# Two hybrid attention and feed-forward layers with top-k key selection

A Trainium2 kernel in raw Bass, and a series of changes to it. Each change is traced through the code, then its result is given.

The kernel runs two attention layers, each followed by a convolutional gated feed-forward layer, on 512 tokens held transposed in `xT`. Weights stream through two slots of `raw`; `w_hi` takes a rounded copy, `w_lo` the remainder, and `product3` sums three matmuls to recover precision. In the first layer `topk_round` builds a `mask` over keys, `scores` writes query-key products into the PSUM banks of `score_bank`, and `logits` adds bias and finds each row's maximum. Every engine has its own instruction stream, and hand-written semaphores such as `l_ok`, `keep_ok`, `w_lo_done` and `f_done` order all buffers and banks.

## The inputs

The reference program's inputs, by name, type and shape:

~~~text
x: float32 [1, 512, 1024]
norm_mix: float32 [2, 1024]
norm_ffn: float32 [2, 1024]
t5_bias: float32 [32, 16]
a_w_in: float32 [1, 1024, 3656]
a_q_norm: float32 [1, 64]
a_k_norm: float32 [1, 64]
a_kidx_norm: float32 [1, 64]
a_w_out: float32 [1, 1024, 1024]
b_w_down: float32 [1, 1024, 416]
b_q_a_norm: float32 [1, 256]
b_kv_a_norm: float32 [1, 128]
b_w_uq: float32 [1, 256, 1536]
b_w_ukv: float32 [1, 128, 2048]
b_q_norm: float32 [1, 96]
b_k_norm: float32 [1, 96]
b_w_out: float32 [1, 1024, 1024]
c_w_in: float32 [0, 1024, 3072]
c_q_norm: float32 [0, 64]
c_k_norm: float32 [0, 64]
c_rel_bias: float32 [0, 16, 192]
c_w_out: float32 [0, 1024, 1024]
f_w_up: float32 [2, 1024, 5632]
f_conv_w: float32 [2, 3, 5632]
f_conv_b: float32 [2, 5632]
f_w_down: float32 [2, 2816, 1024]
~~~

## The kernel

This version passes the check below. Parts that the changes do not touch are left out, as marked.

~~~python
from contextlib import ExitStack
import numpy as np
import concourse.bass as bass
from concourse import mybir
F32 = mybir.dt.float32
F32R = mybir.dt.float32r
BF16 = mybir.dt.bfloat16
ALU = mybir.AluOpType
ACT = mybir.ActivationFunctionType
AX = mybir.AxisListType.X
P = 128
S = 512
D = 1024
KD = D // P
T = S // P
CHUNK = 64
EPS = 1e-6
NEG = -1e30
SCORE_OUT = -3.0e38
SCORE_TAKEN = -3.3e38
SCORE_CUT = -3.2e38
BIG = 3.0e38
H = 16
DH = 64
PAIRS = H // 2
H_IDX = 8
D_IDX = 64
ROT = 32
HALF = ROT // 2
TOPK = min(256, S // 4)
A_QI = 3 * D
A_KI = A_QI + H_IDX * D_IDX
A_SMALL = D_IDX + H_IDX
A_IN = A_KI + A_SMALL
Q_LORA = 256
KV_LORA = 128
B_DOWN = Q_LORA + KV_LORA + ROT
DB = DH + ROT
QW = H * DB
FF = 2816
FT = FF // P
CT = 2 * FT
UP_STEPS = FT // 2
SLOT = 2048
BLOCK_N = [128 * (b + 1) for b in range(T)]
ROW = sum(BLOCK_N)
UNITS = 3 * PAIRS
U_PARTS = (((1, 0, 256), (0, 256, 128)), ((2, 0, 384),), ((3, 0, 512),))
U_COLS = (384, 384, 512)
U_MASK = (0, 384, 768)
MASK_AT = {1: 0, 0: 256, 2: 384, 3: 768}
MIX_AT = (((1, 0), (1, 1), (0, 0)), ((2, 0), (2, 1), (2, 2)), ((3, 0), (3, 1), (3, 2), (3, 3)))
V_KIDX = 36 + 4 * 2 * CT
V_LAT = V_KIDX + D_IDX + 2 * ROT
V_COLS = V_LAT + Q_LORA + KV_LORA
C_COLS = P + 2 * T * HALF
SUMS_BANK = (4, 0, 4, 0)
AHEAD = 5
G_MIX, G_FFN = 0, 16
G_AQ, G_AK, G_BQ, G_BK = 32, 33, 34, 35
G_COLS = 36
U_A = 0
U_AOUT = U_A + 16
U_UP = [U_AOUT + KD, 0]
U_DOWN = [U_UP[0] + 2 * UP_STEPS, 0]
U_B = U_DOWN[0] + FT
U_BOUT = U_B + 6
U_UP[1] = U_BOUT + KD
U_DOWN[1] = U_UP[1] + 2 * UP_STEPS
U_END = U_DOWN[1] + FT
A_CHUNKS = [(A_KI, A_SMALL, "ki"), (A_QI, 512, "qi"), (0, 512, "q"), (512, 512, "q"),
            (D, 512, "k"), (D + 512, 512, "k"), (2 * D, 512, "v"), (2 * D + 512, 512, "v")]
ROUNDS = TOPK // 8
POOL_LO = (U_A + 6, U_A + 16)
TOPK_BEFORE = {3: 4, 4: 8, 5: 8, 6: 9}
TOPK_AMONG = {3: 4, 4: 5, 5: 5, 6: 5}
QI_FROM = 1
assert sum(TOPK_BEFORE.values()) + sum(TOPK_AMONG.values()) == 3 * ROUNDS
ORDER = {0: tuple(range(KD)), 1: (4, 5, 6, 7, 0, 1, 2, 3), 2: (2, 3, 0, 1, 4, 5, 6, 7),
         3: (4, 5, 6, 7, 0, 1, 2, 3), 4: tuple(range(KD))}
def token_tiles(kind):
    return range(QI_FROM if kind == "qi" else 0, T)
def rows_done(c, t):
    return T * (c - 1) + t + 1 - QI_FROM
# ... lines 85 to 98 left out
def score_bank(u, e):
    return 2 * (u % 2) + e
def turn_bank(u, e):
    return 4 + (2 * u + e) % 3
def out_by_scalar(u, e):
    return u % 3 == 2 and e == 1
def outs_before(u, e):
    i, j = u // 3, u % 3
    return i + 1 if out_by_scalar(u, e) else 5 * i + 2 * j + e + 1
class Chain:
    def __init__(self, eng, sem):
        self.eng, self.sem, self.count = eng, sem, 0
    def then_wait(self, ins):
        self.count += 1
        ins.then_inc(self.sem, 1)
        self.eng.wait_ge(self.sem, self.count)
def hybrid_layers_kernel(nc, xt, vectors, t5_bias, a_in_wide, a_in_small, a_w_out, b_w_down, b_w_uq,
                         b_w_ukv, b_w_out, f_up, f_w_down, constants, bucket_of, out):
    bias_rows = nc.dram_tensor("bias_rows", [H, 640], F32, kind="Internal").ap()
    bias_tiles = nc.dram_tensor("bias_tiles", [H, P, S], F32, kind="Internal").ap()
    with ExitStack() as ctx:
        def sb(name, shape, dt=F32, scope=ctx):
            return scope.enter_context(nc.sbuf_tensor(name, shape, dt))
        def sem(name):
            return ctx.enter_context(nc.semaphore(name))
# ... lines 124 to 192 left out
        ps = ctx.enter_context(nc.psum_tensor("ps", [P, 8, 512], F32))
# ... lines 194 to 204 left out
        ki_sq = a_tmp[:, 3200:3264]
        ki_feat = a_sq[0:A_SMALL, :]
        ki_raw = act[:, 21, 0:T * A_SMALL].rearrange("p (t n) -> p t n", t=T)
        qi_tmp = a_tmp[:, 3264:3520].rearrange("p (j n) -> p j n", j=2)
        bucket = v[0:32, 0, 0:640]
        t5 = v[0:32, 1, 0:H]
        bias_mask = act[:, 16:19].rearrange("p a n -> p (a n)")
        bias_sb = act[0:H, 22:24].rearrange("p a n -> p (a n)")[:, 0:640]
        lat = act[:, 0:4, 0:B_DOWN]
        b_scr = act[:, 4, 0:Q_LORA]
        SC_AT = {1: 0, 2: 256, 3: 640}
        w_raw = [sem("w_raw0"), sem("w_raw1")]
        w_first, w_first_hi, w_first_lo = sem("w_first"), sem("w_first_hi"), sem("w_first_lo")
# ... lines 218 to 262 left out
        p_ok = [sem(f"p_ok{n}") for n in range(2)]
        t_ok = [sem(f"t_ok{n}") for n in range(2)]
        pt_act = [sem(f"pt_act{n}") for n in range(2)]
        pt_dve = [sem(f"pt_dve{n}") for n in range(2)]
        o_ok = [sem(f"o_ok{n}") for n in range(2)]
        o_out = [sem(f"o_out{n}") for n in range(2)]
        masked = sem("masked")
        toep_in = [[sem(f"toep_in{p}{e}") for e in range(2)] for p in range(2)]
        r_hi = [sem(f"r_hi{n}") for n in range(4)]
        r_lo = [sem(f"r_lo{n}") for n in range(4)]
        r_used = [sem(f"r_used{n}") for n in range(4)]
        r_done = [sem(f"r_done{n}") for n in range(4)]
        f_done = [sem(f"f_done{n}") for n in range(2)]
# ... lines 276 to 305 left out
        def _(sp):
            def load(u, src, dst=None, k=None):
                s = u % 2 if k is None else k
                if not isinstance(u, int) or u >= 2:
                    sp.wait_ge(w_lo_done, u - 1)
                sp.dma_start(dst if dst is not None else raw[:, s, :], src).then_inc(w_raw[s], 16)
            sp.dma_start(gain, vectors[:, 0:G_COLS]).then_inc(v_in, 16)
            sp.dma_start(xT[:, 0:2, :], xt[:, 0:2, :]).then_inc(x_in[0], 16)
            for s in range(2):
                load(U_A + s, a_in_small[s], raw[:, s, 0:4 * A_SMALL])
            sp.dma_start(bucket, bucket_of).then_inc(b_in, 16)
            sp.dma_start(t5, t5_bias).then_inc(b_in, 16)
            for j in range(1, 4):
                sp.dma_start(xT[:, 2 * j:2 * j + 2, :], xt[:, 2 * j:2 * j + 2, :]).then_inc(x_in[j], 16)
            sp.wait_ge(w_lo_done, U_A + 1)
            sp.dma_start(raw[:, 0, 0:D], a_in_wide[0, 0, :, 0:D]).then_inc(w_first, 16)
            sp.dma_start(raw[:, 0, D:SLOT], a_in_wide[0, 0, :, D:SLOT]).then_inc(w_raw[0], 16)
            sp.dma_start(vec[:, G_COLS:V_COLS], vectors[:, G_COLS:V_COLS]).then_inc(c_in, 16)
            sp.dma_start(con[:], constants).then_inc(c_in, 16)
            load(U_A + 3, a_in_wide[0, 1])
            for c in range(2, len(A_CHUNKS)):
                for s in range(2):
                    load(U_A + 2 * c + s, a_in_wide[c - 1, s])
                if c == 2:
                    sp.wait_ge(rows_sb, 2)
                    sp.dma_start(bias_rows, bias_sb).then_inc(bias_out, 16)
                if c == 3:
                    sp.wait_ge(bias_out, 16)
                    sp.dma_start(bias_tiles, bass.AP(bias_rows.tensor, P - 1, [[640, H], [-1, P], [1, S]]))\
                      .then_inc(bias_out, 16)
            for k in range(2):
                load(U_AOUT + k, a_out_v[k], raw[:, k, 0:D])
            def load_toep(i, e):
                sp.dma_start(toep[i % 2][e][:, :], bias_tiles[2 * i + e]).then_inc(toep_in[i % 2][e], 16)
            sp.wait_ge(bias_out, 32)
            sp.wait_ge(pa_half, len(A_CHUNKS))
            load_toep(0, 0)
            load_toep(0, 1)
            load_toep(1, 0)
            sp.wait_ge(pa_done, rows_done(len(A_CHUNKS) - 1, T - 1))
            load_toep(1, 1)
            for i in range(2, PAIRS):
                for e in range(2):
                    sp.wait_ge(l_ok[0], 6 * (i - 2) + 5 + e)
                    load_toep(i, e)
            for k in range(2, KD):
                load(U_AOUT + k, a_out_v[k], raw[:, k % 2, 0:D])
            def load_ffn(l):
                with sp.Fori(0, UP_STEPS) as i:
                    for s in range(2):
                        load(U_UP[l] + 2 * i + s, f_up[l, i, s], raw[:, s, :], s)
                with sp.Fori(0, FT // 2) as i:
                    for s in range(2):
                        load(U_DOWN[l] + 2 * i + s, down_v[l][2 * i + s], raw[:, s, 0:D], s)
# ... lines 360 to 370 left out
            for k in range(KD):
                sp.wait_ge(x_new[4], k + 1)
                sp.dma_start(out[:, k, :], xT[:, k, :]).then_inc(out_sem, 16)
            sp.wait_ge(out_sem, 16 * KD)
# ... lines 375 to 397 left out
            def tables_of(t, lead):
                return (cos[:, t, :].unsqueeze(1).to_broadcast([P, lead, HALF]),
                        sin[:, t, :].unsqueeze(1).to_broadcast([P, lead, HALF]))
# ... lines 401 to 450 left out
        def _(sc):
            chain = Chain(sc, act_seq)
            def hi(u, free=None, n=None, k=None):
                s = u % 2 if k is None else k
                n = unit_words(u) if n is None else n
                sc.wait_ge(w_raw[s], 8 * (u - s) + 16)
                if free is not None:
                    sc.wait_ge(*free)
                sc.activation(w_hi[:, s, 0:n], raw[:, s, 0:n], ACT.Copy).then_inc(w_hi_done, 1)
            def features_hi(n, k, gain_at):
                if n == 0:
                    sc.wait_ge(x_in[k // 2], 16)
                else:
                    sc.wait_ge(x_new[n], ORDER[n].index(k) + 1)
                sc.activation(h_hi[:, k, :], xT[:, k, :], ACT.Identity,
                              scale=gain[:, gain_at + k:gain_at + k + 1]).then_inc(hi_ok[n], 1)
            def square_of(n, k):
                sc.activation(sq[:, k, :], xT[:, k, :], ACT.Square).then_inc(sq_ok, 1)
            def table(function):
                chain.then_wait(sc.activation(warm[:], eps[:], function))
            def root_of_mean(n):
                sc.wait_ge(zeroed, 2)
                sc.wait_ge(ss_ok, n + 1)
                sc.activation(std[:], ps[:, SUMS_BANK[n], 0:T], ACT.Sqrt, bias=eps[:, 0:1], scale=1.0 / D)\
                    .then_inc(std_ok, 1)
            sc.wait_ge(v_in, 16)
            for k in range(KD):
                features_hi(0, k, G_MIX)
                if k < 2:
                    hi(k)
            sc.wait_ge(rows_mm, 1)
            sc.activation(bias_sb[:, 0:512], ps[0:H, 5, :], ACT.Copy).then_inc(rows_sb, 1)
            sc.activation(bias_sb[:, 512:640], ps[0:H, 6, 0:128], ACT.Copy).then_inc(rows_sb, 1)
            for k in range(KD):
                square_of(0, k)
                if k == 1:
                    sc.wait_ge(w_first, 16)
                    sc.wait_ge(pa_half, 1)
                    sc.activation(w_hi[:, 0, 0:D], raw[:, 0, 0:D], ACT.Copy).then_inc(w_first_hi, 1)
                if k == 2:
                    sc.wait_ge(w_raw[0], 32)
                    sc.activation(w_hi[:, 0, D:SLOT], raw[:, 0, D:SLOT], ACT.Copy).then_inc(w_hi_done, 1)
                if k == 4:
                    sc.wait_ge(ki_mm, 1)
                    sc.activation(ki_feat, ps[0:A_SMALL, 7, :], ACT.Copy).then_inc(ki_out, 1)
            hi(3, (ki_mm, 1))
            sc.wait_ge(ki_mm, 2)
            sc.activation(ki_raw, ps[:, 7, :].rearrange("p (t n) -> p t n", t=T)[:, :, 0:A_SMALL],
                          ACT.Copy).then_inc(ki_out, 1)
            sqn = 0
            tpn = 0
# ... lines 502 to 512 left out
            def turned_out(kind, half, t):
# ... lines 514 to 518 left out
                if kind == "qi":
                    sc.activation(qiT[:, :, cols], bank, ACT.Copy).then_inc(tp_out, 1)
                elif kind == "ki":
                    sc.activation(kiT, ps[:, 4, :], ACT.Copy).then_inc(tp_out, 1)
                elif kind == "q":
                    sc.activation(qT[:, 4 * half:4 * half + 4, cols], bank, ACT.Identity,
# ... lines 525 to 587 left out
            def turned_probs(n, u, e):
                sc.wait_ge(t_ok[n], 2 * u + e + 1)
                w = U_COLS[u % 3]
                sc.activation(probsT[u % 2][:, e, 0:w], ps[:, turn_bank(u, e), 0:w], ACT.Copy)\
                    .then_inc(pt_act[n], 1)
            def pair_out(n, i):
                sc.wait_ge(o_ok[n], i + 1)
                sc.activation(act[:, i, :], ps[:, 7, :], ACT.Copy).then_inc(o_out[n], 1)
            def act_hi(n, kk, b, first):
                if not first:
                    sc.wait_ge(r_used[n], kk - 1)
                sc.activation(a_hi[:, b, :], act[:, kk, :], ACT.Copy).then_inc(r_hi[n], 1)
# ... lines 600 to 638 left out
            def feed_forward(l):
                n = 2 * l + 1
                def tap2(i, q, first):
                    ch = l * CT + (q // 2) * FT + 2 * i + q % 2
                    sc.wait_ge(f_in[l], 4 * i + q + 1)
                    if not first:
                        sc.wait_ge(f_act[l], 2 * i)
                    sc.activation(cv[:, q, :], u_in[:, q, 2:2 + S], ACT.Identity,
                                  bias=conv[:, 3, bass.ds(ch, 1)], scale=conv[:, 2, bass.ds(ch, 1)])\
                        .then_inc(f_t2[l], 1)
                def step(i, first=False, last=False):
                    if first:
                        hi(U_UP[l] + 2, (f_done[l], 2))
                        sc.wait_ge(bc_ok, l + 1)
                        sc.activation(rbc[:], ps[:, 1, :], ACT.Copy).then_inc(rbc_ok, 1)
                    tap2(i, 0, first)
                    tap2(i, 1, first)
                    if first:
                        pass
                    elif last:
                        hi(U_DOWN[l], (f_done[l], 4 * i + 2))
                        act_hi(n, 0, 0, True)
                        act_hi(n, 1, 1, True)
                    else:
                        hi(U_UP[l] + 2 * i + 2, (f_done[l], 4 * i + 2), SLOT, 0)
                    for q in range(2):
                        sc.wait_ge(f_t0[l], 4 * i + q + 1)
                        sc.activation(cv[:, q, :], cv[:, q, :], ACT.Silu).then_inc(f_silu[l], 1)
                    tap2(i, 2, first)
                    tap2(i, 3, first)
                    if last:
                        hi(U_DOWN[l] + 1, (f_done[l], 4 * i + 4))
                    else:
                        hi(U_UP[l] + 2 * i + 3, (f_done[l], 4 * i + 4), SLOT, 1)
                step(0, first=True)
                with sc.Fori(1, UP_STEPS - 1) as i:
                    step(i)
                step(UP_STEPS - 1, last=True)
# ... lines 677 to 690 left out
            def latents_hi(t):
                sc.wait_ge(pb_cT, t + 1)
                bank, cols = ps[:, 4 + t, 0:3 * P].rearrange("p (j n) -> p j n", n=P), slice(t * P, (t + 1) * P)
                sc.activation(cq_hi[:, :, cols], bank[:, 0:2, :], ACT.Copy).then_inc(pb_chi, 1)
                sc.activation(ckv_hi[:, cols], bank[:, 2, :], ACT.Copy).then_inc(pb_chi, 1)
# ... lines 696 to 730 left out
            def head_roots(g):
                sc.wait_ge(m_red, 4 * (g + 1))
                if g >= 4:
                    sc.wait_ge(kss_ok, g - 3)
                sc.activation(hr[:, g % 2, :], hs[:, g % 2, :], ACT.Sqrt, bias=eps[:, 0:1], scale=1.0 / DB)\
                    .then_inc(m_root, 1)
# ... lines 737 to 765 left out
        def _(dve):
            chain = Chain(dve, dve_seq)
            def lo(u, n=None, k=None):
                if isinstance(u, int):
                    if POOL_LO[0] <= u < POOL_LO[1]:
                        return
                    if u == POOL_LO[1]:
                        dve.wait_ge(w_lo_done, u)
                s = u % 2 if k is None else k
                n = unit_words(u) if n is None else n
                dve.wait_ge(w_hi_done, u + 1)
                dve.tensor_tensor(w_lo[:, s, 0:n], raw[:, s, 0:n], w_hi[:, s, 0:n].bitcast(F32), ALU.subtract)\
                    .then_inc(w_lo_done, 1)
            def prepare_lo(n, k, gain_at):
                dve.wait_ge(hi_ok[n], ORDER[n].index(k) + 1)
                dve.scalar_tensor_tensor(h_lo[:, k, :], xT[:, k, :], gain[:, gain_at + k:gain_at + k + 1],
                                         h_hi[:, k, :].bitcast(F32), ALU.mult, ALU.subtract)\
                    .then_inc(lo_ok[n], 1)
            def total_squares(n):
                dve.wait_ge(sq_ok, KD * (n + 1))
                for m in (4, 2):
                    chain.then_wait(dve.tensor_tensor(sq[:, 0:m, :], sq[:, 0:m, :], sq[:, m:2 * m, :], ALU.add))
                dve.tensor_tensor(sq[:, 0, :], sq[:, 0, :], sq[:, 1, :], ALU.add).then_inc(sq_total, 1)
            def token_rstd(n):
                dve.wait_ge(std_ok, n + 1)
                dve.reciprocal(rstd[:], std[:]).then_inc(rstd_ok, 1)
                dve.wait_ge(rstd_ok, n + 1)
# ... lines 793 to 795 left out
            chain.then_wait(dve.memset(q_scale[:, 1:2], DB ** -0.5))
            chain.then_wait(dve.scalar_tensor_tensor(q_scale[0:DH, 1:2], gain[0:DH, G_BQ:G_BQ + 1], DB ** -0.5,
                                                     gain[0:DH, G_BK:G_BK + 1], ALU.mult, ALU.mult))
            for k in range(KD):
                prepare_lo(0, k, G_MIX)
                if k < 2:
                    lo(k)
            dve.wait_ge(w_first_hi, 1)
            dve.tensor_tensor(w_lo[:, 0, 0:D], raw[:, 0, 0:D], w_hi[:, 0, 0:D].bitcast(F32), ALU.subtract)\
                .then_inc(w_first_lo, 1)
            dve.wait_ge(w_hi_done, 3)
            dve.tensor_tensor(w_lo[:, 0, D:SLOT], raw[:, 0, D:SLOT], w_hi[:, 0, D:SLOT].bitcast(F32),
                              ALU.subtract).then_inc(w_lo_done, 1)
            lo(3)
            dve.wait_ge(c_in, 16 * 2)
            def head_factors():
                chain.then_wait(dve.reciprocal(hf[:, 0, 0:8], hr[:, 0, 0:8]))
            def rotate_queries(t):
# ... lines 814 to 821 left out
                chain.then_wait(dve.tensor_tensor(x2, x2, c, ALU.mult))
                dve.tensor_tensor(x1, x1, t1, ALU.subtract).then_inc(qi_rot, 1)
                dve.tensor_tensor(x2, x2, t2, ALU.add).then_inc(qi_rot, 1)
                dve.wait_ge(qi_rot, 2 * (t + 1 - QI_FROM))
            def topk_round(r):
                b, q = 1 + r // ROUNDS, r % ROUNDS
                at, n = SC_AT[b], BLOCK_N[b]
                left = score[:, at:at + n] if q == 0 else work[:, at:at + n]
                chain.then_wait(dve.max(best8[:], left))
                chain.then_wait(dve.match_replace(work[:, at:at + n], best8[:], left, SCORE_TAKEN))
                if q == ROUNDS - 1:
                    dve.tensor_scalar(mask[:, MASK_AT[b]:MASK_AT[b] + n], work[:, at:at + n],
                                      SCORE_CUT, NEG, ALU.is_gt, ALU.mult).then_inc(keep_ok, 1)
            def mask_bias(u):
                i, at0 = u // 3, U_MASK[u % 3]
                if i == 0:
                    dve.wait_ge(keep_ok, 2 + u)
                if u % 3 == 0:
                    dve.wait_ge(toep_in[i % 2][0], 16 * (i // 2 + 1))
                for b, at, w in U_PARTS[u % 3]:
                    ins = dve.tensor_tensor(bias_mask[:, at0 + at:at0 + at + w], toep[i % 2][0][:, S - w:S],
                                            mask[:, at0 + at:at0 + at + w], ALU.add)
                ins.then_inc(masked, 1)
            def logits(n, u):
                i, slot = u // 3, u % 4
                for e in range(2):
                    if n == 0 and e == 0:
                        dve.wait_ge(masked, u + 1)
                    elif n == 0 and u % 3 == 0:
                        dve.wait_ge(toep_in[i % 2][1], 16 * (i // 2 + 1))
                    dve.wait_ge(s_ok[n], 2 * u + e + 1)
                    for p, (b, at, w) in enumerate(U_PARTS[u % 3]):
                        if n:
                            add = corner[:, S - w:S]
                        elif e:
                            add = toep[i % 2][1][:, S - w:S]
                        else:
                            add = bias_mask[:, U_MASK[u % 3] + at:U_MASK[u % 3] + at + w]
                        dve.nop(nofuse=True)
                        ins = dve.tensor_tensor_reduce(probs[slot][:, e, at:at + w],
                                                       ps[:, score_bank(u, e), at:at + w], add,
                                                       -1.0, BIG, ALU.add, ALU.min,
                                                       neg_max[:, slot, e, p:p + 1])
                    ins.then_inc(l_ok[n], 1)
            def inverse_sums(n, u):
                slot, parts = u % 4, len(U_PARTS[u % 3])
                dve.wait_ge(e_ok[n], 2 * u + 2)
                dve.reciprocal(inv_sum[:, slot, :, 0:parts], sums[:, slot, :, 0:parts]).then_inc(r_ok[n], 1)
# ... lines 870 to 872 left out
            for c, (c0, n, kind) in list(enumerate(A_CHUNKS))[1:]:
# ... lines 874 to 877 left out
                if c == 1:
                    token_rstd(0)
                    dve.tensor_copy(ident16[:], ident)
                    chain.then_wait(dve.memset(mask[:, MASK_AT[0]:MASK_AT[0] + P], 0.0))
                    dve.memset(mask[0:CHUNK, MASK_AT[0] + CHUNK:MASK_AT[0] + P], NEG).then_inc(keep_ok, 1)
                    for t in range(T):
                        dve.wait_ge(ki_root, t + 1)
# ... lines 885 to 910 left out
                                                 ALU.mult, ALU.mult).then_inc(pa_free, 1)
                    among = TOPK_AMONG.get(c, 0)
                    for r in range(among * t // T, among * (t + 1) // T):
                        topk_round(topk_done + r)
                topk_done += TOPK_AMONG.get(c, 0)
                if c == len(A_CHUNKS) - 1:
                    for u in range(3):
                        mask_bias(u)
                    logits(0, 0)
                    logits(0, 1)
                    inverse_sums(0, 0)
                    logits(0, 2)
                    mask_bias(3)
                else:
                    lo(U_A + 2 * c + 3)
                if c == 2:
                    dve.wait_ge(pa_free, T)
                    for b in range(1, T):
                        at, w = SC_AT[b], BLOCK_N[b]
                        for h in range(H_IDX):
                            dve.wait_ge(ix_relu, ixn + 1)
                            if h == 0:
                                dve.wait_ge(bias_out, 16)
                                dve.tensor_scalar(score[:, at:at + w], relu[ixn % 3][:, 0:w], wi[:, b, 0:1],
                                                  None, ALU.mult).then_inc(ix_acc, 1)
                            else:
                                dve.wait_ge(ix_acc, ixn)
                                dve.scalar_tensor_tensor(score[:, at:at + w], relu[ixn % 3][:, 0:w],
                                                         wi[:, b, h:h + 1], score[:, at:at + w],
                                                         ALU.mult, ALU.add).then_inc(ix_acc, 1)
                            ixn += 1
                        dve.wait_ge(ix_acc, ixn)
                        chain.then_wait(dve.memset(score[0:CHUNK, at + w - CHUNK:at + w], SCORE_OUT))
            def turned_probs(n, u, e):
                dve.wait_ge(t_ok[n], 2 * u + e + 1)
                w = U_COLS[u % 3]
                dve.tensor_copy(probsT[u % 2][:, e, 0:w], ps[:, turn_bank(u, e), 0:w]).then_inc(pt_dve[n], 1)
            def act_lo(n, kk, b):
                dve.wait_ge(r_hi[n], kk + 1)
                dve.tensor_tensor(a_lo[:, b, :], act[:, kk, :], a_hi[:, b, :].bitcast(F32), ALU.subtract)\
                    .then_inc(r_lo[n], 1)
            def attention(n):
                for s in range(UNITS):
# ... lines 954 to 956 left out
                        act_lo(2 * n, 0, 0)
                    for e in range(2):
                        if not out_by_scalar(s, e):
                            turned_probs(n, s, e)
                    if s + 3 < UNITS:
                        logits(n, s + 3)
                    if n == 0 and s + 4 < UNITS:
                        mask_bias(s + 4)
                    if n == 1 and s == UNITS - 4:
                        lo(U_BOUT)
                    if s == UNITS - 2:
                        lo((U_AOUT, U_BOUT)[n] + 1)
                        act_lo(2 * n, 1, 1)
            def onto_residual(n, u0, tiles, n_next, gain_at, nxt):
# ... lines 971 to 975 left out
                if n_next < 4:
                    half = unit_words(nxt) // 2
                    dve.wait_ge(w_hi_upper, n + 1)
                    dve.tensor_tensor(w_lo[:, 0, D:D + half], raw[:, 0, D:D + half],
                                      w_hi[:, 0, D:D + half].bitcast(F32), ALU.subtract).then_inc(w_lo_upper, 1)
                for j, k in enumerate(order):
                    dve.wait_ge(r_done[n], j + 1)
                    dve.tensor_tensor(xT[:, k, :], xT[:, k, :], ps[:, k, :], ALU.add).then_inc(x_new[n_next], 1)
                    if n_next < 4 and 0 < j < KD - 1:
                        prepare_lo(n_next, order[j - 1], gain_at)
                if n_next < 4:
                    lo(nxt, half)
                    for k in order[KD - 2:]:
                        prepare_lo(n_next, k, gain_at)
                    lo(nxt + 1)
                    total_squares(n_next)
                    if nxt == U_B:
                        lo(U_B + 2)
                    token_rstd(n_next)
            def feed_forward(l):
                n = 2 * l + 1
                for t in range(T):
                    dve.tensor_scalar(diag[:, t, :], ident, rstd[:, t:t + 1], None, ALU.mult)\
                        .then_inc(diag_ok, 1)
                lo(U_UP[l] + 2)
                chain.then_wait(dve.memset(u_in[:, :, 0:2], 0.0))
                dve.wait_ge(rbc_ok, l + 1)
                def scaled(i, q, first):
                    dve.wait_ge(f_done[l], 4 * i + q + 1)
                    if not first:
                        dve.wait_ge(f_t0[l], 4 * i + q - 3)
                    dve.tensor_tensor(u_in[:, q, 2:2 + S], ps[:, 4 + q, :], rbc[:], ALU.mult).then_inc(f_in[l], 1)
                def taps(i, qs):
                    for q in qs:
                        ch = l * CT + (q // 2) * FT + 2 * i + q % 2
                        dve.wait_ge(f_t2[l], 4 * i + q + 1)
                        dve.scalar_tensor_tensor(cv[:, q, :], u_in[:, q, 1:1 + S], conv[:, 1, bass.ds(ch, 1)],
                                                 cv[:, q, :], ALU.mult, ALU.add).then_inc(f_t1[l], 1)
                    for q in qs:
                        ch = l * CT + (q // 2) * FT + 2 * i + q % 2
                        dve.wait_ge(f_t1[l], 4 * i + q + 1)
                        dve.scalar_tensor_tensor(cv[:, q, :], u_in[:, q, 0:S], conv[:, 0, bass.ds(ch, 1)],
                                                 cv[:, q, :], ALU.mult, ALU.add).then_inc(f_t0[l], 1)
                def ffn_step(i, first=False, last=False):
                    scaled(i, 0, first)
                    scaled(i, 1, first)
                    if first:
                        pass
                    elif last:
                        lo(U_DOWN[l])
                        act_lo(n, 0, 0)
                        act_lo(n, 1, 1)
                    else:
                        lo(U_UP[l] + 2 * i + 2, SLOT, 0)
                    taps(i, (0, 1))
                    scaled(i, 2, first)
                    scaled(i, 3, first)
                    taps(i, (2, 3))
                    if last:
                        lo(U_DOWN[l] + 1)
                    dve.wait_ge(f_t0[l], 4 * i + 4)
                    for q in range(2):
                        dve.wait_ge(f_silu[l], 2 * i + q + 1)
                        dve.tensor_tensor(act[:, 2 * i + q, :], cv[:, q, :], cv[:, 2 + q, :], ALU.mult)\
                            .then_inc(f_act[l], 1)
                    if not last:
                        lo(U_UP[l] + 2 * i + 3, SLOT, 1)
                ffn_step(0, first=True)
                with dve.Fori(1, UP_STEPS - 1) as i:
                    ffn_step(i)
                ffn_step(UP_STEPS - 1, last=True)
# ... lines 1047 to 1050 left out
            def latents_raw(t):
                dve.wait_ge(pb_done, t + 1)
                dve.tensor_scalar(lat[:, t, :], ps[:, t, 0:B_DOWN], rstd[:, t:t + 1], None, ALU.mult)\
                    .then_inc(pb_raw, 1)
            def latents_normed(t):
                dve.wait_ge(pb_root, 2 * (t + 1))
                dve.wait_ge(pb_raw, t + 1)
                chain.then_wait(dve.reciprocal(small[:, t, 4:6], small[:, t, 2:4]))
                for j, cols in enumerate((slice(0, Q_LORA), slice(Q_LORA, Q_LORA + KV_LORA))):
                    dve.scalar_tensor_tensor(lat[:, t, cols], lat[:, t, cols], small[:, t, 4 + j:5 + j],
                                             g_lat[:, cols], ALU.mult, ALU.mult).then_inc(pb_lat, 1)
# ... lines 1062 to 1142 left out
        def _(pe):
            def token_sums(n):
                bank = SUMS_BANK[n]
                pe.wait_ge(zeroed, 2)
                if n:
                    pe.wait_ge(sq_total, n)
                else:
                    pe.wait_ge(sq_sum, KD - 1)
                pe.wait_ge(lo_ok[n], KD)
                for t in range(T):
                    ins = pe.matmul(ps[:, bank, t:t + 1], sq[:, 0, t * P:(t + 1) * P], ones[:, 0:1],
                                    start=True, stop=True)
                ins.then_inc(ss_ok, 1)
            pe.wait_ge(b_in, 16 * 2)
            pe.matmul(ps[0:H, 5, :], t5, bucket[:, 0:512], start=True, stop=True)
            pe.matmul(ps[0:H, 6, 0:128], t5, bucket[:, 512:640], start=True, stop=True).then_inc(rows_mm, 1)
            for k in range(KD):
                if k % 4 == 0:
                    pe.wait_ge(w_lo_done, k // 4 + 1)
                pe.wait_ge(lo_ok[0], k + 1)
                cols = slice((k % 4) * A_SMALL, (k % 4 + 1) * A_SMALL)
                ins = product3(pe, ps[0:A_SMALL, 7, :], w_hi[:, k // 4, cols], w_lo[:, k // 4, cols],
                               h_hi[:, k, :], h_lo[:, k, :], k == 0, k == KD - 1)
                if k == 3:
                    ins.then_inc(pa_half, 1)
            ins.then_inc(ki_mm, 1)
            def scores(n, u):
                i, j = u // 3, u % 3
                if u >= 2:
                    pe.wait_ge(l_ok[n], 2 * (u - 2) + 2)
                if n == 0:
                    if i == 0:
                        pe.wait_ge(keep_ok, 2 + j)
                    pe.matmul(ps[:, score_bank(u, 1), 0:U_COLS[j]], ident16[:],
                              mask[:, U_MASK[j]:U_MASK[j] + U_COLS[j]], start=True, stop=False)
                    for b, at, w in U_PARTS[j]:
                        for e in range(2):
                            part, rows = slice(e * DH, (e + 1) * DH), slice(b * P, (b + 1) * P)
                            ins = pe.matmul(ps[:, score_bank(u, e), at:at + w], qT[part, i, rows],
                                            act[part, 8 + i, 0:w], start=e == 0,
                                            stop=e == 0 or at + w == U_COLS[j])
                            if at + w == U_COLS[j]:
                                ins.then_inc(s_ok[n], 1)
                else:
                    if j == 0 and i == 2:
                        pe.wait_ge(k_ev_act, 2 * T)
                    if j == 0 and i == 4:
# ... lines 1190 to 1203 left out
            def index_pair(p):
# ... lines 1205 to 1207 left out
                for n in (2 * p, 2 * p + 1):
                    h = n % H_IDX
                    r = D_IDX * (h % 2)
                    pe.matmul(ps[:, 4 + n % 4, 0:BLOCK_N[b]], qiT[r:r + D_IDX, h // 2, b * P:(b + 1) * P],
                              kiT[r:r + D_IDX, 0:BLOCK_N[b]], start=True, stop=True).then_inc(ix_mm, 1)
            for c, (c0, n, kind) in list(enumerate(A_CHUNKS))[1:]:
                for s in range(2):
                    split = c == 1 and s == 0
                    if split:
                        pe.wait_ge(w_first_lo, 1)
                        for t in token_tiles(kind):
                            rows(c, s, t, (0, 1))
                    pe.wait_ge(w_lo_done, U_A + 2 * c + s + 1)
                    if c == 3 and s == 0:
                        pe.wait_ge(tp_out, T + 1 - QI_FROM)
# ... lines 1223 to 1316 left out
            def tile_product(d, b, start, stop):
                cols = slice(d * P, (d + 1) * P)
                return product3(pe, ps[:, d, :], w_hi[:, b, cols], w_lo[:, b, cols], a_hi[:, b, :],
                                a_lo[:, b, :], start, stop)
# ... lines 1321 to 1339 left out
            def onto_residual(n, u0, tiles):
                def rows(i, first=False):
                    for b in range(2):
                        pe.wait_ge(w_lo_done, u0 + 2 * i + b + 1)
                        pe.wait_ge(r_lo[n], 2 * i + b + 1)
                        for d in range(KD) if n % 2 or not first else (4, 5, 6, 7):
# ... lines 1346 to 1355 left out
                with pe.Fori(1, tiles // 2 - 1) as i:
                    rows(i)
                pe.wait_ge(w_lo_done, u0 + tiles - 1)
                pe.wait_ge(r_lo[n], tiles - 1)
                for d in ORDER[n + 1][:AHEAD]:
                    tile_product(d, 0, False, False)
                pe.wait_ge(w_lo_done, u0 + tiles)
                pe.wait_ge(r_lo[n], tiles)
                for j, d in enumerate(ORDER[n + 1]):
                    if j >= AHEAD:
                        tile_product(d, 0, False, False)
                    tile_product(d, 1, False, True).then_inc(r_done[n], 1)
            def feed_forward(l):
                n = 2 * l + 1
                def sums_between():
                    token_sums(n)
                def roots_between():
                    for t in range(T):
                        pe.wait_ge(diag_ok, T * l + t + 1)
                        ins = pe.matmul(ps[:, 1, t * P:(t + 1) * P], ones[:], diag[:, t, :], start=True, stop=True)
                    ins.then_inc(bc_ok, 1)
                def channels(i, q, first, between=None):
                    s, part = q // 2, q % 2
                    if part == 0:
                        pe.wait_ge(w_lo_done, U_UP[l] + 2 * i + s + 1)
                    if not first:
                        pe.wait_ge(f_in[l], 4 * i + q - 3)
                    for k in range(KD):
                        if k == KD // 2 and between:
                            between()
                        cols = slice(k * 2 * P + part * P, k * 2 * P + (part + 1) * P)
                        ins = product3(pe, ps[:, 4 + q, :], w_hi[:, s, cols], w_lo[:, s, cols], h_hi[:, k, :],
                                       h_lo[:, k, :], k == 0, k == KD - 1)
                    ins.then_inc(f_done[l], 1)
                pe.wait_ge(w_lo_upper, n)
                for j, k in enumerate(ORDER[n]):
                    if j == 4:
                        pe.wait_ge(w_lo_done, U_UP[l] + 1)
                    pe.wait_ge(lo_ok[n], j + 1)
                    for q in range(2):
                        cols = slice((2 * k + q) * P, (2 * k + q + 1) * P)
                        ins = product3(pe, ps[:, 4 + q, :], w_hi[:, 0, cols], w_lo[:, 0, cols], h_hi[:, k, :],
                                       h_lo[:, k, :], j == 0, j == KD - 1)
                        if j == KD - 1:
                            ins.then_inc(f_done[l], 1)
                channels(0, 2, True, sums_between)
                channels(0, 3, True, roots_between)
                with pe.Fori(1, UP_STEPS) as i:
                    for q in range(4):
                        channels(i, q, False)
            attention(0)
            onto_residual(0, U_AOUT, KD)
            feed_forward(0)
            onto_residual(1, U_DOWN[0], FT)
            def down(j, t):
                k = ORDER[2][j]
                at = (D * (k // 2) + B_DOWN * (k % 2)) if k < 4 else B_DOWN * (k - 4)
                cols, tok = slice(at, at + B_DOWN), slice(t * P, (t + 1) * P)
                return product3(pe, ps[:, t, 0:B_DOWN], h_hi[:, k, tok], h_lo[:, k, tok],
                                w_hi[:, k // 4, cols], w_lo[:, k // 4, cols], j == 0, j == KD - 1)
            pe.wait_ge(w_lo_upper, 2)
            for j in range(4):
                if j == 2:
                    pe.wait_ge(w_lo_done, U_B + 1)
                for t in (2, 3, 0, 1):
                    pe.wait_ge(lo_ok[2], max(j + 1, ORDER[2].index(t)))
                    ins = down(j, t)
            ins.then_inc(pb_half, 1)
            pe.wait_ge(w_lo_done, U_B + 2)
            for t in range(T):
                for k in range(4, KD):
# ... lines 1427 to 1433 left out
            def turn_latents(t):
                pe.wait_ge(pb_lat, 2 * (t + 1))
                for j in range(3):
                    ins = pe.transpose(ps[:, 4 + t, j * P:(j + 1) * P], lat[:, t, j * P:(j + 1) * P], ident)
                ins.then_inc(pb_cT, 1)
            def heads(g):
                tok = slice((g % 4) * P, (g % 4 + 1) * P)
                pe.wait_ge(pb_clo, 2 * (g % 4 + 1))
                for k in range(2 if g < 4 else 1):
                    if g == 0:
                        if k == 1:
                            turn_latents(1)
                        pe.wait_ge(w_lo_done, U_B + 3 + k)
                    for c in range(4):
                        if g == 0 and k == 0:
# ... lines 1449 to 1507 left out
def product3(pe, dst, s_hi, s_lo, m_hi, m_lo, start, stop):
    pe.matmul(dst, s_hi, m_hi, start=start, stop=False)
    pe.matmul(dst, s_hi, m_lo, start=False, stop=False)
    return pe.matmul(dst, s_lo, m_hi, start=False, stop=stop)
# ... lines 1512 to 1523 left out
def columns(*vectors):
    return np.concatenate([np.asarray(v).reshape(-1, P).T for v in vectors], axis=1)
def kernel(**inputs):
# ... lines 1527 to 1532 left out
    def chunk(c0, n):
        return w_in[:, :, :, c0:c0 + n].transpose(0, 2, 1, 3).reshape(2, P, 4 * n)
# ... lines 1535 to 1538 left out
    arrays = {
        "xt": a["x"][0].T.reshape(KD, P, S).transpose(1, 0, 2),
        "vectors": np.concatenate([columns(
            a["norm_mix"], a["norm_ffn"], np.tile(a["a_q_norm"][0], 2), np.tile(a["a_k_norm"][0], 2),
# ... lines 1543 to 1556 left out
    for name in arrays:
        arrays[name] = np.ascontiguousarray(arrays[name])
        aps[name] = nc.dram_tensor(f"in_{name}", arrays[name].shape, F32, kind="ExternalInput").ap()
    aps["out"] = nc.dram_tensor("out_y", (P, KD, S), F32, kind="ExternalOutput").ap()
# ... lines 1561 to 1565 left out
~~~

## The check

Each version is built for the chip and then run in the instruction-level simulator with its race detector on. The run must end, and the outputs must be finite and agree with the reference within bounds. A version can fail by a data race (a PSUM bank conflict among them), a semaphore race, a deadlock, NaN or inf, wrong values, a read of memory that it has not written, or a refusal by the build. The simulator fills memory that was never written with NaN and refuses most reads of bytes that still belong to an earlier tile.

## Change 1, to the kernel above

~~~diff
--- before.py
+++ after.py
@@ -1367,22 +1367,13 @@
                     tile_product(d, 1, False, True).then_inc(r_done[n], 1)
             def feed_forward(l):
                 n = 2 * l + 1
-                def sums_between():
-                    token_sums(n)
-                def roots_between():
-                    for t in range(T):
-                        pe.wait_ge(diag_ok, T * l + t + 1)
-                        ins = pe.matmul(ps[:, 1, t * P:(t + 1) * P], ones[:], diag[:, t, :], start=True, stop=True)
-                    ins.then_inc(bc_ok, 1)
-                def channels(i, q, first, between=None):
+                def channels(i, q, first):
                     s, part = q // 2, q % 2
                     if part == 0:
                         pe.wait_ge(w_lo_done, U_UP[l] + 2 * i + s + 1)
                     if not first:
                         pe.wait_ge(f_in[l], 4 * i + q - 3)
                     for k in range(KD):
-                        if k == KD // 2 and between:
-                            between()
                         cols = slice(k * 2 * P + part * P, k * 2 * P + (part + 1) * P)
                         ins = product3(pe, ps[:, 4 + q, :], w_hi[:, s, cols], w_lo[:, s, cols], h_hi[:, k, :],
                                        h_lo[:, k, :], k == 0, k == KD - 1)
@@ -1398,8 +1389,13 @@
                                        h_lo[:, k, :], j == 0, j == KD - 1)
                         if j == KD - 1:
                             ins.then_inc(f_done[l], 1)
-                channels(0, 2, True, sums_between)
-                channels(0, 3, True, roots_between)
+                token_sums(n)
+                channels(0, 2, True)
+                for t in range(T):
+                    pe.wait_ge(diag_ok, T * l + t + 1)
+                    ins = pe.matmul(ps[:, 1, t * P:(t + 1) * P], ones[:], diag[:, t, :], start=True, stop=True)
+                ins.then_inc(bc_ok, 1)
+                channels(0, 3, True)
                 with pe.Fori(1, UP_STEPS) as i:
                     for q in range(4):
                         channels(i, q, False)
~~~

The change takes `token_sums(n)` and the `diag` matmuls out of the middle of the `channels(0, 2)` and `channels(0, 3)` loops and issues each before the loop it used to split. Two things are to be checked: whether `sq_total` and `diag_ok` can be posted without any `f_done` signal from the `channels` call that now follows, and whether banks 0 and 1 of `ps` are free at the earlier writes.

In `channels` the increment `ins.then_inc(f_done[l], 1)` stands below the `k` loop, so the four `k` steps that used to precede each moved call posted nothing. `f_done[l]` is 2 at `token_sums(n)` and 3 at the `diag` matmuls in both orders. On the Vector engine `total_squares(n_next)` and `token_rstd(n_next)` belong to `onto_residual`, and the `diag_ok` loop opens `feed_forward`, ahead of the `f_done[l]` wait in `scaled`. `token_rstd` needs `std_ok`, which follows `ss_ok`, posted by `token_sums` itself. The chain takes no count from the next `channels` call.

`SUMS_BANK[1]` and `SUMS_BANK[3]` are 0, `diag` writes bank 1, and the two `channels` calls use banks 6 and 7. The eight adds into `xT` read `ps[:, k, :]`, banks 0 and 1 included. The eighth `lo_ok[n]` comes from a `prepare_lo` that waits for eight `hi_ok[n]`, and the last `features_hi` waits for eight `x_new[n]`, one from each add. `pe.wait_ge(lo_ok[n], KD)` therefore finds both banks read.

Verdict: it passes the check.

Result: the version passed the check.

## Change 2, to the kernel above

~~~diff
--- before.py
+++ after.py
@@ -1173,14 +1173,15 @@
                 if n == 0:
                     if i == 0:
                         pe.wait_ge(keep_ok, 2 + j)
-                    pe.matmul(ps[:, score_bank(u, 1), 0:U_COLS[j]], ident16[:],
-                              mask[:, U_MASK[j]:U_MASK[j] + U_COLS[j]], start=True, stop=False)
+                    for e in range(2):
+                        pe.matmul(ps[:, score_bank(u, e), 0:U_COLS[j]], ident16[:],
+                                  mask[:, U_MASK[j]:U_MASK[j] + U_COLS[j]], start=True, stop=False)
                     for b, at, w in U_PARTS[j]:
                         for e in range(2):
                             part, rows = slice(e * DH, (e + 1) * DH), slice(b * P, (b + 1) * P)
                             ins = pe.matmul(ps[:, score_bank(u, e), at:at + w], qT[part, i, rows],
-                                            act[part, 8 + i, 0:w], start=e == 0,
-                                            stop=e == 0 or at + w == U_COLS[j])
+                                            act[part, 8 + i, 0:w], start=False,
+                                            stop=at + w == U_COLS[j])
                             if at + w == U_COLS[j]:
                                 ins.then_inc(s_ok[n], 1)
                 else:
~~~

The change makes `scores` start both score banks of a unit with an `ident16` by `mask` matmul, and the query-key products of both heads then accumulate onto it. Two things are to be checked: whether the `l_ok[n]` wait covers the last read of `score_bank(u, 0)` before the new matmul, and whether the `e == 0` logits stay right with `mask` also present in `bias_mask`.

`score_bank(u, e)` is `2 * (u % 2) + e`, so units `u` and `u - 2` share banks. `logits` increments `l_ok[n]` once per head, on the last `tensor_tensor_reduce` of that head's bank, so unit `u - 2` brings it to `2 * (u - 2) + 2`. `scores` waits for that number above the new loop. For units 0 and 1 no wait stood between the old mask matmul and the first product into `score_bank(u, 0)`, so the new matmul has the same waits in front of it.

The mask matmul covers `U_COLS[j]` columns with `start=True`. By the Trainium skill's page "PSUM — Partial Sum Buffer" this sets their bits, and products with `start=False` add there. A kept entry of `mask` is 0, so adding it twice changes nothing. A dropped entry now gets -1e30 from the bank and -1e30 from `bias_mask`: -2e30, finite in float32 and below `BIG` in magnitude. Every row keeps entries, 128 in blocks 1 to 3 and at least 64 in block 0, so they set the maximum and dropped weights stay zero.

Verdict: it passes the check.

Result: the version passed the check.

## Change 3, on top of change 2

~~~diff
--- before.py
+++ after.py
@@ -208,7 +208,6 @@
         qi_tmp = a_tmp[:, 3264:3520].rearrange("p (j n) -> p j n", j=2)
         bucket = v[0:32, 0, 0:640]
         t5 = v[0:32, 1, 0:H]
-        bias_mask = act[:, 16:19].rearrange("p a n -> p (a n)")
         bias_sb = act[0:H, 22:24].rearrange("p a n -> p (a n)")[:, 0:640]
         lat = act[:, 0:4, 0:B_DOWN]
         b_scr = act[:, 4, 0:Q_LORA]
@@ -266,7 +265,6 @@
         pt_dve = [sem(f"pt_dve{n}") for n in range(2)]
         o_ok = [sem(f"o_ok{n}") for n in range(2)]
         o_out = [sem(f"o_out{n}") for n in range(2)]
-        masked = sem("masked")
         toep_in = [[sem(f"toep_in{p}{e}") for e in range(2)] for p in range(2)]
         r_hi = [sem(f"r_hi{n}") for n in range(4)]
         r_lo = [sem(f"r_lo{n}") for n in range(4)]
@@ -832,34 +830,17 @@
                 if q == ROUNDS - 1:
                     dve.tensor_scalar(mask[:, MASK_AT[b]:MASK_AT[b] + n], work[:, at:at + n],
                                       SCORE_CUT, NEG, ALU.is_gt, ALU.mult).then_inc(keep_ok, 1)
-            def mask_bias(u):
-                i, at0 = u // 3, U_MASK[u % 3]
-                if i == 0:
-                    dve.wait_ge(keep_ok, 2 + u)
-                if u % 3 == 0:
-                    dve.wait_ge(toep_in[i % 2][0], 16 * (i // 2 + 1))
-                for b, at, w in U_PARTS[u % 3]:
-                    ins = dve.tensor_tensor(bias_mask[:, at0 + at:at0 + at + w], toep[i % 2][0][:, S - w:S],
-                                            mask[:, at0 + at:at0 + at + w], ALU.add)
-                ins.then_inc(masked, 1)
             def logits(n, u):
                 i, slot = u // 3, u % 4
                 for e in range(2):
-                    if n == 0 and e == 0:
-                        dve.wait_ge(masked, u + 1)
-                    elif n == 0 and u % 3 == 0:
-                        dve.wait_ge(toep_in[i % 2][1], 16 * (i // 2 + 1))
+                    if n == 0 and u % 3 == 0:
+                        dve.wait_ge(toep_in[i % 2][e], 16 * (i // 2 + 1))
+                    add = toep[i % 2][e] if n == 0 else corner
                     dve.wait_ge(s_ok[n], 2 * u + e + 1)
                     for p, (b, at, w) in enumerate(U_PARTS[u % 3]):
-                        if n:
-                            add = corner[:, S - w:S]
-                        elif e:
-                            add = toep[i % 2][1][:, S - w:S]
-                        else:
-                            add = bias_mask[:, U_MASK[u % 3] + at:U_MASK[u % 3] + at + w]
                         dve.nop(nofuse=True)
                         ins = dve.tensor_tensor_reduce(probs[slot][:, e, at:at + w],
-                                                       ps[:, score_bank(u, e), at:at + w], add,
+                                                       ps[:, score_bank(u, e), at:at + w], add[:, S - w:S],
                                                        -1.0, BIG, ALU.add, ALU.min,
                                                        neg_max[:, slot, e, p:p + 1])
                     ins.then_inc(l_ok[n], 1)
@@ -914,13 +895,10 @@
                         topk_round(topk_done + r)
                 topk_done += TOPK_AMONG.get(c, 0)
                 if c == len(A_CHUNKS) - 1:
-                    for u in range(3):
-                        mask_bias(u)
                     logits(0, 0)
                     logits(0, 1)
                     inverse_sums(0, 0)
                     logits(0, 2)
-                    mask_bias(3)
                 else:
                     lo(U_A + 2 * c + 3)
                 if c == 2:
@@ -960,8 +938,6 @@
                             turned_probs(n, s, e)
                     if s + 3 < UNITS:
                         logits(n, s + 3)
-                    if n == 0 and s + 4 < UNITS:
-                        mask_bias(s + 4)
                     if n == 1 and s == UNITS - 4:
                         lo(U_BOUT)
                     if s == UNITS - 2:
@@ -1382,8 +1358,6 @@
                     if not first:
                         pe.wait_ge(f_in[l], 4 * i + q - 3)
                     for k in range(KD):
-                        if k == KD // 2 and between:
-                            between()
                         cols = slice(k * 2 * P + part * P, k * 2 * P + (part + 1) * P)
                         ins = product3(pe, ps[:, 4 + q, :], w_hi[:, s, cols], w_lo[:, s, cols], h_hi[:, k, :],
                                        h_lo[:, k, :], k == 0, k == KD - 1)
@@ -1399,8 +1373,13 @@
                                        h_lo[:, k, :], j == 0, j == KD - 1)
                         if j == KD - 1:
                             ins.then_inc(f_done[l], 1)
-                channels(0, 2, True, sums_between)
-                channels(0, 3, True, roots_between)
+                token_sums(n)
+                channels(0, 2, True)
+                for t in range(T):
+                    pe.wait_ge(diag_ok, T * l + t + 1)
+                    ins = pe.matmul(ps[:, 1, t * P:(t + 1) * P], ones[:], diag[:, t, :], start=True, stop=True)
+                ins.then_inc(bc_ok, 1)
+                channels(0, 3, True)
                 with pe.Fori(1, UP_STEPS) as i:
                     for q in range(4):
                         channels(i, q, False)
~~~

The change removes `bias_mask`, `masked` and `mask_bias`, has `logits` add `toep` directly for both heads, and issues `token_sums` and the `diag` matmuls before their `channels` calls. Two things are to be checked: whether `toep_in` and `l_ok[0]` order every read of `toep[i % 2][e]` against its loads, and whether `sq_total` and `diag_ok` can be posted before the `channels` calls that now follow them.

Each `load_toep(i, e)` adds 16 to `toep_in[i % 2][e]`, and pair `i` is load `i // 2 + 1` of its buffer. `logits` waits for `16 * (i // 2 + 1)` at the pair's first unit, and the other two units follow on the same queue. Reloading waits for `l_ok[0]` at `6 * (i - 2) + 5 + e`. The last unit of pair `i - 2` is `3 * (i - 2) + 2`; its two heads post increments `6 * (i - 2) + 5` and `6 * (i - 2) + 6`, each after that head's last read. Pair 2 needs counts 5 and 6, which units 0 to 2 post from pair 0's loads. `mask` reaches both heads through the `ident16` matmul, so `toep` alone remains to be added.

`total_squares(n_next)` runs in the Vector engine's `onto_residual`, for 1, 2 and 3, which meets `token_sums(1)` and `token_sums(3)`. The `diag_ok` loop opens its `feed_forward`, ahead of `scaled`. The two `f_done[l]` posts of the `j == KD - 1` step already precede `token_sums(n)`, and the matmuls skipped over posted nothing. The `lo_ok[n]` wait in `token_sums` still stands ahead of the writes to banks 0 and 1.

Verdict: it passes the check.

Result: the version passed the check.

## Change 4, on top of change 3

~~~diff
--- before.py
+++ after.py
@@ -32,6 +32,8 @@
 A_KI = A_QI + H_IDX * D_IDX
 A_SMALL = D_IDX + H_IDX
 A_IN = A_KI + A_SMALL
+KI_WORDS = 4 * A_SMALL
+AWAKE = 14
 Q_LORA = 256
 KV_LORA = 128
 B_DOWN = Q_LORA + KV_LORA + ROT
@@ -307,20 +309,20 @@
                 if not isinstance(u, int) or u >= 2:
                     sp.wait_ge(w_lo_done, u - 1)
                 sp.dma_start(dst if dst is not None else raw[:, s, :], src).then_inc(w_raw[s], 16)
+            sp.dma_start(xT[:, 0:2, :], xt[:, 0:2, :]).then_inc(x_in[0], 16)
             sp.dma_start(gain, vectors[:, 0:G_COLS]).then_inc(v_in, 16)
-            sp.dma_start(xT[:, 0:2, :], xt[:, 0:2, :]).then_inc(x_in[0], 16)
             for s in range(2):
-                load(U_A + s, a_in_small[s], raw[:, s, 0:4 * A_SMALL])
+                load(U_A + s, a_in_small[s], raw[:, 1, s * KI_WORDS:(s + 1) * KI_WORDS])
             sp.dma_start(bucket, bucket_of).then_inc(b_in, 16)
             sp.dma_start(t5, t5_bias).then_inc(b_in, 16)
             for j in range(1, 4):
                 sp.dma_start(xT[:, 2 * j:2 * j + 2, :], xt[:, 2 * j:2 * j + 2, :]).then_inc(x_in[j], 16)
-            sp.wait_ge(w_lo_done, U_A + 1)
             sp.dma_start(raw[:, 0, 0:D], a_in_wide[0, 0, :, 0:D]).then_inc(w_first, 16)
+            sp.wait_ge(w_hi_done, U_A + 1)
             sp.dma_start(raw[:, 0, D:SLOT], a_in_wide[0, 0, :, D:SLOT]).then_inc(w_raw[0], 16)
-            sp.dma_start(vec[:, G_COLS:V_COLS], vectors[:, G_COLS:V_COLS]).then_inc(c_in, 16)
             sp.dma_start(con[:], constants).then_inc(c_in, 16)
             load(U_A + 3, a_in_wide[0, 1])
+            sp.dma_start(vec[:, G_COLS:V_COLS], vectors[:, G_COLS:V_COLS]).then_inc(c_in, 16)
             for c in range(2, len(A_CHUNKS)):
                 for s in range(2):
                     load(U_A + 2 * c + s, a_in_wide[c - 1, s])
@@ -471,21 +473,23 @@
                 sc.wait_ge(ss_ok, n + 1)
                 sc.activation(std[:], ps[:, SUMS_BANK[n], 0:T], ACT.Sqrt, bias=eps[:, 0:1], scale=1.0 / D)\
                     .then_inc(std_ok, 1)
+            sc.wait_ge(zeroed, 2)
+            table(ACT.Identity)
             sc.wait_ge(v_in, 16)
             for k in range(KD):
                 features_hi(0, k, G_MIX)
                 if k < 2:
-                    hi(k)
+                    words = slice(k * KI_WORDS, (k + 1) * KI_WORDS)
+                    sc.wait_ge(w_raw[k], 16)
+                    sc.activation(w_hi[:, 1, words], raw[:, 1, words], ACT.Copy).then_inc(w_hi_done, 1)
+            sc.wait_ge(w_first, 16)
+            sc.activation(w_hi[:, 0, 0:D], raw[:, 0, 0:D], ACT.Copy).then_inc(w_first_hi, 1)
             sc.wait_ge(rows_mm, 1)
             sc.activation(bias_sb[:, 0:512], ps[0:H, 5, :], ACT.Copy).then_inc(rows_sb, 1)
             sc.activation(bias_sb[:, 512:640], ps[0:H, 6, 0:128], ACT.Copy).then_inc(rows_sb, 1)
             for k in range(KD):
                 square_of(0, k)
                 if k == 1:
-                    sc.wait_ge(w_first, 16)
-                    sc.wait_ge(pa_half, 1)
-                    sc.activation(w_hi[:, 0, 0:D], raw[:, 0, 0:D], ACT.Copy).then_inc(w_first_hi, 1)
-                if k == 2:
                     sc.wait_ge(w_raw[0], 32)
                     sc.activation(w_hi[:, 0, D:SLOT], raw[:, 0, D:SLOT], ACT.Copy).then_inc(w_hi_done, 1)
                 if k == 4:
@@ -957,14 +961,12 @@
                 for j, k in enumerate(order):
                     dve.wait_ge(r_done[n], j + 1)
                     dve.tensor_tensor(xT[:, k, :], xT[:, k, :], ps[:, k, :], ALU.add).then_inc(x_new[n_next], 1)
-                    if n_next < 4 and 0 < j < KD - 1:
+                    if n_next < 4 and j:
                         prepare_lo(n_next, order[j - 1], gain_at)
                 if n_next < 4:
                     lo(nxt, half)
-                    for k in order[KD - 2:]:
-                        prepare_lo(n_next, k, gain_at)
+                    prepare_lo(n_next, order[KD - 1], gain_at)
                     lo(nxt + 1)
-                    total_squares(n_next)
                     if nxt == U_B:
                         lo(U_B + 2)
                     token_rstd(n_next)
@@ -1129,6 +1131,9 @@
                     ins = pe.matmul(ps[:, bank, t:t + 1], sq[:, 0, t * P:(t + 1) * P], ones[:, 0:1],
                                     start=True, stop=True)
                 ins.then_inc(ss_ok, 1)
+            pe.wait_ge(zeroed, 1)
+            for _ in range(AWAKE):
+                pe.matmul(ps[:, 6, P:2 * P], ones[:], ones[:], start=True, stop=True)
             pe.wait_ge(b_in, 16 * 2)
             pe.matmul(ps[0:H, 5, :], t5, bucket[:, 0:512], start=True, stop=True)
             pe.matmul(ps[0:H, 6, 0:128], t5, bucket[:, 512:640], start=True, stop=True).then_inc(rows_mm, 1)
@@ -1136,8 +1141,8 @@
                 if k % 4 == 0:
                     pe.wait_ge(w_lo_done, k // 4 + 1)
                 pe.wait_ge(lo_ok[0], k + 1)
-                cols = slice((k % 4) * A_SMALL, (k % 4 + 1) * A_SMALL)
-                ins = product3(pe, ps[0:A_SMALL, 7, :], w_hi[:, k // 4, cols], w_lo[:, k // 4, cols],
+                cols = slice(k * A_SMALL, (k + 1) * A_SMALL)
+                ins = product3(pe, ps[0:A_SMALL, 7, :], w_hi[:, 1, cols], w_lo[:, 1, cols],
                                h_hi[:, k, :], h_lo[:, k, :], k == 0, k == KD - 1)
                 if k == 3:
                     ins.then_inc(pa_half, 1)
@@ -1358,6 +1363,8 @@
                     if not first:
                         pe.wait_ge(f_in[l], 4 * i + q - 3)
                     for k in range(KD):
+                        if k == KD // 2 and between:
+                            between()
                         cols = slice(k * 2 * P + part * P, k * 2 * P + (part + 1) * P)
                         ins = product3(pe, ps[:, 4 + q, :], w_hi[:, s, cols], w_lo[:, s, cols], h_hi[:, k, :],
                                        h_lo[:, k, :], k == 0, k == KD - 1)
@@ -1373,13 +1380,8 @@
                                        h_lo[:, k, :], j == 0, j == KD - 1)
                         if j == KD - 1:
                             ins.then_inc(f_done[l], 1)
-                token_sums(n)
-                channels(0, 2, True)
-                for t in range(T):
-                    pe.wait_ge(diag_ok, T * l + t + 1)
-                    ins = pe.matmul(ps[:, 1, t * P:(t + 1) * P], ones[:], diag[:, t, :], start=True, stop=True)
-                ins.then_inc(bc_ok, 1)
-                channels(0, 3, True)
+                channels(0, 2, True, sums_between)
+                channels(0, 3, True, roots_between)
                 with pe.Fori(1, UP_STEPS) as i:
                     for q in range(4):
                         channels(i, q, False)
~~~

The change moves the `ki` weights to slot 1, reorders startup, adds `AWAKE` matmuls, restores the `between` calls, and drops `total_squares` from the Vector engine's `onto_residual`. Two things are to be checked: whether the Vector engine's `lo(k)` fills the `w_lo[:, 1]` words that `product3` reads, and whether `sq_total` still reaches the count that `token_sums` awaits.

`KI_WORDS` is 288, and both small loads now land in slot 1, at `raw[:, 1, 0:288]` and `raw[:, 1, 288:576]`. The Scalar engine copies them into the same words of `w_hi` and posts `w_hi_done` 1 and 2. `product3` reads `w_lo[:, 1, cols]` over those 576 words. The Vector engine still calls `lo(k)`, where `s = u % 2`, so `lo(0)` subtracts `w_hi[:, 0, 0:n]` from `raw[:, 0, 0:n]`.

Slot 0 of `raw` is first filled by the `w_first` load, the tenth DMA that the SP stream issues. `lo(0)` waits only for `w_hi_done` 1, which needs the first three: `xT[:, 0:2, :]`, `gain` and the first small load. The `w_first_hi` wait that would order slot 0 comes after the loop. `lo(0)` therefore reads words of `raw` that nothing has written.

`token_sums(1)` waits for `sq_total` 1, and the deleted call `total_squares(n_next)` was the printed one that posted it. The stall of `token_sums(1)` lies in `feed_forward(0)`, behind `attention(0)`, so the startup read is met first.

Verdict: it reads memory that it has not written, or goes out of bounds.

Result: the version read memory that it had not written, or went out of bounds.

~~~text
RuntimeError: Attempt to read data for sbuf tensor raw (id: 7) accessed memory that's uninitialized
~~~
